# A change to a kernel

A Trainium2 kernel in raw Bass. Each change is traced through the code before it is run; then its result is given, and at the end why.

## The inputs

From the reference program:

~~~python
D_MODEL = 1024
BATCH = 1
SEQ = 1024
DEPTH = 1
DEC_BATCH = 8
DEC_SEQ = 8
PAST_LEN = 4096
PAGE_SIZE = 128
ATTN_HEADS = 4
QK_DIM = 64
V_DIM = 2 * QK_DIM
ATTN_WIDTH = ATTN_HEADS * V_DIM
QK_COLS = ATTN_HEADS * 2 * QK_DIM
ROT_DIM = QK_DIM // 4
ROPE_THETA = 500000.0
Q_BLOCK = 128
RG_WIDTH = D_MODEL - ATTN_WIDTH
RG_BLOCKS = 8
RG_BLOCK_W = RG_WIDTH // RG_BLOCKS
RG_C = 8.0
CONV_WIDTH = 4
MIX_WIDTH = ATTN_WIDTH + RG_WIDTH
IN_WIDTH = 2 * QK_COLS + ATTN_WIDTH + 2 * RG_WIDTH
PEER_HEADS = 8
PEER_KEYS = 128
PEER_EXPERTS = PEER_KEYS * PEER_KEYS
PEER_TOPK = 16
PEER_QHALF = 128
PEER_BLOCK = 128
PLE_DIM = 256
LN_EPS = 1e-5
DEEPNORM_ALPHA = (2.0 * DEPTH) ** 0.25
DEEPNORM_BETA = (8.0 * DEPTH) ** -0.25
kernel_name = 'hybrid_diffattn_rglru_peer_step'
~~~

The reference program's inputs, by name, type and shape:

~~~text
x_prompt: float32 [1, 1024, 1024]
x_sample: float32 [8, 8, 1024]
p_prompt: float32 [1, 1, 1024, 256]
p_sample: float32 [1, 8, 8, 256]
cache_k: float32 [1, 320, 128, 4, 128]
cache_v: float32 [1, 320, 128, 4, 128]
state_h: float32 [1, 8, 512]
state_conv: float32 [1, 8, 3, 512]
page_table: int32 [8, 32]
w_in: float32 [1, 1024, 2560]
lambda_q1: float32 [1, 64]
lambda_k1: float32 [1, 64]
lambda_q2: float32 [1, 64]
lambda_k2: float32 [1, 64]
subln_g: float32 [1, 128]
conv_w: float32 [1, 4, 512]
conv_b: float32 [1, 512]
rg_wa: float32 [1, 8, 64, 64]
rg_ba: float32 [1, 512]
rg_wx: float32 [1, 8, 64, 64]
rg_bx: float32 [1, 512]
rg_lambda: float32 [1, 512]
w_out: float32 [1, 1024, 1024]
ln1_g: float32 [1, 1024]
ln1_b: float32 [1, 1024]
peer_wq: float32 [1, 1024, 2048]
peer_keys: float32 [1, 8, 2, 128, 128]
peer_u: float32 [1, 16384, 1024]
peer_v: float32 [1, 16384, 1024]
ln2_g: float32 [1, 1024]
ln2_b: float32 [1, 1024]
ple_w: float32 [1, 256, 1024]
ple_gate_w: float32 [1, 1024, 1024]
ple_gate_b: float32 [1, 1024]
~~~

## The kernel

This version passes the check below. Parts that the changes do not touch are left out, as marked.

~~~python
import math
from contextlib import ExitStack
import concourse.bass as bass
from concourse import mybir
F32 = mybir.dt.float32
I32 = mybir.dt.int32
U32 = mybir.dt.uint32
ALU = mybir.AluOpType
ACT = mybir.ActivationFunctionType
AX_X = mybir.AxisListType.X
P = 128
D = 1024
KC = D // P
SEQ = 1024
NT = SEQ // P
DB, DS = 8, 8
SR = DB * DS
# ... lines 18 to 26 left out
CW = 4
PH, PK, TOPK = 8, 128, 16
NGT = 4
NDT = NT - NGT
NR = 3
NSC = 3
GB = 32
PLE = 256
EPS = 1e-5
ALPHA = 2.0 ** 0.25
# ... lines 37 to 42 left out
        self.eng, self.sem, self.n = eng, sem, 0
    def add(self, ins):
        ins.then_inc(self.sem, 1)
        self.n += 1
# ... lines 47 to 56 left out
def program(nc, a, o):
# ... lines 58 to 64 left out
        def sem(name):
            sems.append(nc.alloc_semaphore(name=name))
            return sems[-1]
# ... lines 68 to 73 left out
    with top:
        sb, _, sem = maker(top)
        ident = sb("ident", [P, P])
# ... lines 77 to 90 left out
        wq = sb("wq", [P, KC, 2 * PH * PK])
# ... lines 92 to 99 left out
        with ExitStack() as c1:
            sb1, _, _ = maker(c1)
# ... lines 102 to 107 left out
            with ExitStack() as c2:
                sb2, _, sem2 = maker(c2)
# ... lines 110 to 125 left out
            sb1, _, sem1 = maker(c1)
# ... lines 127 to 141 left out
def constants(nc, a, maker, ident, nlam, g_row, causal, smask, cbase, hmask, sel, rgp, hba, sp4, rope, ahead):
    with ExitStack() as ctx:
        sb, ps, sem = maker(ctx)
# ... lines 145 to 158 left out
        with nc.Block() as block:
            @block.sync
            def _(sp):
# ... lines 162 to 174 left out
            def _(pool):
# ... lines 176 to 186 left out
            def _(pe):
# ... lines 188 to 192 left out
            def _(act):
# ... lines 194 to 200 left out
            def _(dve):
# ... lines 202 to 249 left out
def projection(nc, a, o, maker, ident, rgp, hba, sp4, rope, qTs, kTs, mixS, mixR, kT, qT, v_all,
               w_in, s_w, xrow, s_x, spare):
    with ExitStack() as ctx:
        sb, ps, sem = maker(ctx)
        wab = sb("wab", [P, 2, RC, P])
        xT = spare[:, D:2 * D].rearrange("p (k t) -> p k t", k=KC)
# ... lines 256 to 275 left out
        B = [ps(f"p_bank{n}") for n in range(8)]
        s_rg = sem("s_rg")
        s_zero = sem("s_zero")
        s_st = sem("s_st")
# ... lines 280 to 287 left out
        with nc.Block() as block:
            @block.sync
            def _(sp):
# ... lines 291 to 324 left out
            def _(pool):
# ... lines 326 to 331 left out
            def _(pe):
# ... lines 333 to 390 left out
                def states_out(src_x, src_h, G, n):
                    L = src_x.shape[3] - (CW - 1)
# ... lines 393 to 423 left out
            def _(act):
# ... lines 425 to 429 left out
                def rg_tail(t, R, L, dec_t):
                    G = R // L
# ... lines 432 to 497 left out
            def _(dve):
# ... lines 499 to 504 left out
                def rg_tail(t, R, L, dec_t, inp_t, hb_t, y_dst):
                    G = R // L
# ... lines 507 to 534 left out
                def conv(t, R, L, xr_t, carry):
                    G = R // L
# ... lines 537 to 613 left out
def prompt_attention(nc, maker, ident, nlam, g_row, causal, kT, qT, v_all, mixA, spare, ahead, zeros, gate_d, s_gz):
    with ExitStack() as ctx:
        sb, ps, sem = maker(ctx)
        NQ = 4
# ... lines 618 to 629 left out
        TB = [ps(f"a_t{n}") for n in range(2)]
        OB = [ps(f"a_o{n}") for n in range(2)]
# ... lines 632 to 638 left out
        def wait(eng, sm, value):
            if not isinstance(value, int) or value > 0:
                eng.wait_ge(sm, value)
# ... lines 642 to 649 left out
        with nc.Block() as block:
            @block.sync
            def _(sp):
# ... lines 653 to 659 left out
            def _(pool):
# ... lines 661 to 678 left out
            def _(pe):
                def scores(hd, i):
                    G = hd * NT + i
# ... lines 682 to 719 left out
            def _(act):
                def exps(hd, i):
                    G = hd * NT + i
# ... lines 723 to 728 left out
                def turned(hd, k):
                    wait(act, s["o"], hd * NT + k - 1)
                    for g, js in enumerate(blocks(k)):
                        act.wait_ge(s["t"], hd * NG + groups[k] - len(blocks(k)) + g + 1)
                        act.activation(wT[k % 2][:, 4 * g:4 * g + len(js), :],
                                       TB[g][:, 0:len(js) * P].rearrange("p (j q) -> p j q", q=P),
                                       ACT.Copy).then_inc(s["te"], 1)
# ... lines 736 to 756 left out
            def _(dve):
# ... lines 758 to 765 left out
                def join(hd, k):
# ... lines 767 to 771 left out
                    wait(dve, s["t"], hd * NG + groups[k - 2] if k > 1 else
# ... lines 773 to 800 left out
class LayerNorm:
# ... lines 802 to 808 left out
    def deviation(self, act, n, R):
        act.wait_ge(self.s_var, n + 1)
        act.activation(self.sd[0:R, 1:2], self.sd[0:R, 0:1], ACT.Sqrt).then_inc(self.s_sd, 1)
    def run(self, dve, ch, n, R, r):
        ch.sync()
        for h in range(2):
            ch.add(dve.bn_stats(self.st[0:R, h, :], r[0:R, h * 512:h * 512 + 512]))
        ch.sync()
        ch.add(dve.bn_aggr(self.mv[0:R, :], self.st[0:R, :, :]))
        ch.sync()
        dve.tensor_scalar(self.sd[0:R, 0:1], self.mv[0:R, 1:2], EPS, None, ALU.add).then_inc(self.s_var, 1)
        dve.wait_ge(self.s_sd, n + 1)
        ch.add(dve.reciprocal(self.sd[0:R, 2:3], self.sd[0:R, 1:2]))
        ch.sync()
        ch.add(dve.tensor_scalar(r[0:R, :], r[0:R, :], self.mv[0:R, 0:1], self.sd[0:R, 2:3],
                                 ALU.subtract, ALU.mult))
        ch.sync()
        ch.add(dve.tensor_tensor(r[0:R, :], r[0:R, :], self.g[0:R, :], ALU.mult))
        ch.sync()
        return dve.tensor_tensor(r[0:R, :], r[0:R, :], self.b[0:R, :], ALU.add)
# ... lines 829 to 834 left out
def prompt_mix(nc, a, maker, mixA, mixR, x1_d, w_out, g1, b1, s_wo, ahead):
    with ExitStack() as ctx:
        sb, ps, sem = maker(ctx)
        mc = [sb(f"mc{n}", [P, KC, P]) for n in range(2)]
        res = [sb(f"res{n}", [P, D]) for n in range(2)]
        B = [[ps(f"m_b{n}{h}") for h in range(2)] for n in range(2)]
        ln = LayerNorm(sb, sem, "ln1", g1, b1)
        s_res = [sem(f"s_m_res{n}") for n in range(2)]
        s_st = [sem(f"s_m_st{n}") for n in range(2)]
        names = ("c", "mm", "sum", "x1", "ch", "tick")
        s = {n: sem("s_m_" + n) for n in names}
        with nc.Block() as block:
            @block.sync
            def _(sp):
# ... lines 849 to 851 left out
                def store(g, n):
                    sp.wait_ge(s["x1"], 2 * g + n + 1)
                    sp.dma_start(rows(x1_d, (2 * g + n) * P, P), res[n][:]).then_inc(s_st[n], 16)
                    sp.wait_ge(s_st[n], 16 * g + 16)
# ... lines 856 to 868 left out
            def _(pool):
# ... lines 870 to 878 left out
            def _(pe):
                def tile(T, n):
                    pe.wait_ge(s["c"], T + 1)
                    if not isinstance(T, int):
                        pe.wait_ge(s["sum"], T - 1)
# ... lines 884 to 887 left out
            def _(act):
                pairs(act, lambda T, n: ln.deviation(act, T, P))
            @block.vector
            def _(dve):
                ch = Chain(dve, s["ch"])
                dve.wait_ge(s_wo, 16 * (KC + 2))
                with dve.Fori(0, NT // 2) as g:
                    for n in range(2):
                        dve.wait_ge(s_res[n], 16 * g + 16)
                        dve.wait_ge(s["mm"], 2 * g + n + 1)
                        for h in range(2):
                            part = res[n][:, h * 512:h * 512 + 512]
                            last = dve.scalar_tensor_tensor(out=part, in0=part, scalar=ALPHA, in1=B[n][h][:],
                                                            op0=ALU.mult, op1=ALU.add)
                            if h == 0:
                                ch.add(last)
                        last.then_inc(s["sum"], 1)
                        dve.wait_ge(s["sum"], 2 * g + n + 1)
                        ln.run(dve, ch, 2 * g + n, P, res[n]).then_inc(s["x1"], 1)
# ... lines 907 to 913 stand in the diff
    UN, NOH, NPB = 4, 2, 3
    NC = 4 * TOPK + (TOPK - 4) * 4
    NBAT = 2 * PH
    GP = 4
    NG = NPG // GP
    KEYS = PAST + DS
    HS = PH * SR // P
    NSTEP = NGT * PH + HS
    NPOS = NSTEP * TOPK
    with ExitStack() as ctx:
        sb, ps, sem = maker(ctx)
        def carver(flat):
            room = [0]
            def carve(shape):
                n = math.prod(shape[1:])
                part = flat[0:shape[0], room[0]:room[0] + n]
                room[0] += n
                if len(shape) == 2:
                    return part
                if len(shape) == 3:
                    return part.rearrange("p (a b) -> p a b", a=shape[1])
                return part.rearrange("p (a b c) -> p a b c", a=shape[1], b=shape[2])
            return carve
# ... lines 937 to 944 left out
        e_room = sb("e_room", [P, 4 * D])
        w_room = sb("w_room", [P, 8 * D])
# ... lines 947 to 961 left out
        ident2 = sb("ident2", [P, SR])
# ... lines 963 to 965 left out
        carve = carver(k_room)
        keysT = carve([P, 2 * PH, PK])
        qTt = [carve([P, 2, DT]) for n in range(2)]
        carve = carver(e_room)
# ... lines 970 to 976 left out
        carve = carver(wq[:].rearrange("p k n -> p (k n)")[:, 4 * D + NR * KC * 2 * PK:])
# ... lines 978 to 981 left out
        sc2, cand = carve([P, 2, PK]), carve([P, UN, NC])
# ... lines 983 to 989 left out
        carve = carver(w_room)
        pg = [carve([P, GP, AW]) for n in range(2)] + [
            u_room[:, NOH:, :].rearrange("p n d -> p (n d)").rearrange("p (g d) -> p g d", g=GP)]
        kTp = carve([P, H, GP * P])
        qst, kst = carve([P, H, H * DS]), carve([P, H, DS])
        wTs = carve([P, GP * H * DS])
        wTn = carve([DS, H * DS])
        vnew = carve([DS, AW])
        oP = carve([P, DB, VD])
        oS = oP[0:H * DS]
        w_out = w_room.rearrange("p (k n) -> p k n", k=KC)
        x1S = w_room[:, 0:KC * SR].rearrange("p (k t) -> p k t", k=KC)
        ln = LayerNorm(sb, sem, "ln1s", xb[0], facc0)
        room = wq[:].rearrange("p k n -> p (k n)")
        room = carver(room[:, 4 * D:])
        Ud = [room([P, D]) for n in range(NUD)]
        facc = [facc0, room([P, D])]
        UT = [room([P, KC, P]) for n in range(2)]
        G = [room([P, NDT, 4, P]) for n in range(2)]
        gA = [room([P, DT]) for n in range(2)]
        Vd = [w_room[:, n * D:(n + 1) * D] for n in range(NVD)]
        acc = k_room[:, 0:NDT * D].rearrange("p (m d) -> p m d", m=NDT)
# ... lines 1012 to 1023 stand in the diff
        TQ, AQ, OQ = B[2:4], B[4:6], (B[0:2], B[6:8])
        s_u = [sem(f"s_u{n}") for n in range(NU)]
        s_v = [sem(f"s_v{n}") for n in range(NV)]
        s_ud = [sem(f"s_ud{n}") for n in range(NUD)]
        s_vd = [sem(f"s_vd{n}") for n in range(NVD)]
        s_g = [sem(f"s_g{n}") for n in range(2)]
        s_gs = [sem(f"s_gs{n}") for n in range(NSC)]
        s_gst = [sem(f"s_gst{n}") for n in range(2)]
        s_xn = [sem(f"s_xn{n}") for n in range(2 * UN)]
# ... lines 1033 to 1040 stand in the diff
                 "fs", "wo", "mm", "sum", "nsq", "nsd", "on", "ot", "x1", "xg", "xst", "xs", "gb", "w2", "x2",
                 "xSt", "xSa", "xSd", "pp", "pT", "tp", "xT", "z", "l", "zr", "lr", "tg", "y",
                 "fold", "jp", "jT", "oh1", "oh2", "oh3", "sq", "gq", "ge", "dx", "xp", "xpa", "xpd",
                 "dT", "dTe", "dA", "dge", "dW", "dO", "dadd", "ufree", "vfree", "gg", "w")
        s = {n: sem("s_e_" + n) for n in names}
        def wait(eng, sm, value):
            if value > 0:
                eng.wait_ge(sm, value)
        def turned(bank, R):
            return bank[:].rearrange("p (c t) -> p c t", c=4)[:, :, 0:R]
        def tile_at(n):
            return NGT + n if n < NDT else n - NDT
        def load_xn(eng, n):
            eng.dma_start(xn[n], rows(x1_d, tile_at(n) * P, P)).then_inc(s_xn[n], 16)
        def x_turn_pe(pe, n):
            pe.wait_ge(s_xn[n], 16)
            for r, (bank, done) in enumerate(((B[0], "xTa"), (B[3], "xTd"))):
                wait(pe, s[done], n)
                for c in range(4):
                    k = 4 * r + c
                    last = pe.transpose(bank[:, c * P:c * P + P], xn[n][:, k * P:k * P + P], ident[:])
                last.then_inc(s["xt"], 1)
        def x_turn_act(act, n):
            i = n % UN
            act.wait_ge(s["xt"], 2 * n + 1)
            act.activation(x1T[n // UN][:, 0:4, i * P:i * P + P], turned(B[0], P), ACT.Copy).then_inc(s["xTa"], 1)
        def x_turn_dve(dve, n):
            i = n % UN
            dve.wait_ge(s["xt"], 2 * n + 2)
            dve.tensor_copy(x1T[n // UN][:, 4:8, i * P:i * P + P], turned(B[3], P)).then_inc(s["xTd"], 1)
        def keys_pe(pe, t):
            if t == 0:
                pe.wait_ge(s["kr"], 32)
            wait(pe, s["kte"], t - 1)
# ... lines 1075 to 1078 left out
        def keys_act(act, t):
            act.wait_ge(s["kt"], t + 1)
            act.activation(keysT[:, 4 * t:4 * t + 4, :], B[1 + t % 2][:].rearrange("p (c n) -> p c n", c=4),
                           ACT.Copy).then_inc(s["kte"], 1)
        def q_pe(pe, e, y):
# ... lines 1084 to 1090 left out
            if k == 0:
                wait(pe, s["qe"], 2 * (e - 1) + m + 1)
# ... lines 1093 to 1096 left out
        def q_act(act, e, m):
            act.wait_ge(s["q"], 2 * e + m + 1)
            wait(act, s["sc"], 2 * (e - 2) + 2)
            act.activation(qTt[e % 2][:, m, :], B[m][:], ACT.Copy).then_inc(s["qe"], 1)
# ... lines 1101 to 1115 left out
        def sample_q_act(act, b):
            act.wait_ge(s["qs"], UN * (b + 1))
            act.wait_ge(s["sc"], 2 * (NBAT - 2) + 2)
            act.activation(qTt[NBAT % 2][:, b, :], B[b][:], ACT.Copy).then_inc(s["qe"], 1)
        def score_pe(pe, e, r):
            pe.wait_ge(s["qe"], 2 * e + 2)
            wait(pe, s["sce"], 2 * e + r)
# ... lines 1123 to 1135 left out
        def score_act(act, e, r):
            R = P
            act.wait_ge(s["sc"], 2 * e + r + 1)
            wait(act, s["rk"], e - 1)
            act.activation(sc[e % 2][0:R, 2 * r:2 * r + 2, :, :].rearrange("p u m k -> p (u m k)"), B[2][0:R, :],
                           ACT.Copy).then_inc(s["sce"], 1)
# ... lines 1142 to 1170 left out
        def rank_place_dve(dve, ch, e):
# ... lines 1172 to 1175 left out
            wait(dve, s["ex"], e)
            dve.tensor_tensor(dts[0:R], ts[0:R], ts[0:R, :, 0:1].to_broadcast(shape), ALU.subtract).then_inc(s["dts"], 1)
# ... lines 1178 to 1189 left out
        def rank_index_dve(dve, ch, e, n):
# ... lines 1191 to 1197 left out
            dst = i12d[n][:, :, e // 2, :] if e < NBAT and e % 2 == 0 else i12[0:R, n]
# ... lines 1199 to 1209 left out
        def rank_gate_dve(dve, ch, e):
            R = P
            h, group = e // 2, e % 2
            if e == NBAT:
                dst, ids = gt_all[:, NGT, 0:UN, :], idx_all[:, NGT, 0:UN, :]
            elif group == 0:
                dst, ids = gd[:, :, h, :], idf[:]
            else:
                dst, ids = gt_all[:, 0:NGT, h, :], idx_all[:, 0:NGT, h, :]
# ... lines 1219 to 1507 left out
        def quad_act(act, q):
# ... lines 1509 to 1513 left out
            dst = gst[b % 2].rearrange("p (e t) -> p e t", t=GB)[:, :, 4 * n:4 * n + 4]
# ... lines 1515 to 1601 left out
        def refill(act, f):
            act.dma_start(ring[f % NR], head_of(a, (f + NR) % PH)).then_inc(s_wq[f % NR], 16)
# ... lines 1604 to 1667 left out
        def load_u(sp, c):
            wait(sp, s["dT"], 2 * (c - NUD) + 2)
            src = a["peer_u"].rearrange("(p c) d -> p c d", c=PK)[:, c, :]
            sp.dma_start(Ud[c % NUD], src).then_inc(s_ud[c % NUD], 16)
        def load_v(sp, c):
            wait(sp, s["dO"], 2 * NDT * (c // 4 - 1))
            src = a["peer_v"].rearrange("(p c) d -> p c d", c=PK)[:, c, :]
            sp.dma_start(Vd[c % NVD], src).then_inc(s_vd[c % NVD], 16)
        def load_g(sp, n):
            wait(sp, s["dW"], 4 * (n - 1))
# ... lines 1678 to 1681 left out
            dst = G[n % 2][:, NSC, :, :].rearrange("p c t -> p (c t)").rearrange("p (b c t) -> p b c t", c=4, t=GB)
            sp.dma_start(dst, src).then_inc(s_g[n % 2], 16)
            for m in range(NSC):
                if n == 0:
                    sp.wait_ge(s_gs[m], 16 * PH * TOPK)
                src = gate_d[m].rearrange("(p c) t -> p c t", c=PK)[:, 4 * n:4 * n + 4, :]
                sp.dma_start(G[n % 2][:, m, :, :], src).then_inc(s_g[n % 2], 16)
        def dense_turn_pe(pe, c):
            pe.wait_ge(s_ud[c % NUD], 16 * (c // NUD + 1))
            for r in range(2):
                wait(pe, s["dTe"], 2 * (c - 1) + r + 1)
# ... lines 1693 to 1696 left out
        def dense_turn_act(act, c):
            wait(act, s["dA"], c - 1)
            for r in range(2):
                act.wait_ge(s["dT"], 2 * c + r + 1)
                act.activation(UT[c % 2][:, 4 * r:4 * r + 4, :], TQ[r][:].rearrange("p (k e) -> p k e", k=4),
                               ACT.Copy).then_inc(s["dTe"], 1)
        def dense_meet_pe(pe, c):
            pe.wait_ge(s["dTe"], 2 * c + 2)
            wait(pe, s["dge"], c - 1)
# ... lines 1706 to 1708 left out
        def dense_gelu_act(act, c):
            wait(act, s["dW"], c - 1)
            act.wait_ge(s["dA"], c + 1)
            act.activation(gA[c % 2], AQ[c % 2][:, 0:DT], ACT.Gelu_apprx_tanh).then_inc(s["dge"], 1)
        def dense_gate_dve(dve, c):
            n = c // 4
            if c % 4 == 0:
                dve.wait_ge(s_g[n % 2], 16 * NDT * (n // 2 + 1))
                wait(dve, s["dO"], 2 * NDT * (n - 1))
            dve.wait_ge(s["dge"], c + 1)
# ... lines 1719 to 1723 left out
            dve.tensor_tensor(WT[n % 2][:, c % 4, at:].rearrange("p (b t) -> p b t", t=GB),
                              gA[c % 2][:, at:].rearrange("p (b t) -> p b t", t=GB), hot[:, :, c % 4, :],
                              ALU.mult).then_inc(s["dW"], 1)
        def dense_weigh_pe(pe, n, m):
            i = n * NDT + m
            if m == 0:
                pe.wait_ge(s["dW"], 4 * n + 4)
                for c in range(4 * n, 4 * n + 4):
                    pe.wait_ge(s_vd[c % NVD], 16 * (c // NVD + 1))
            for b in range(2):
                wait(pe, s["dadd"], 2 * (i - 2) + b + 1)
# ... lines 1735 to 1737 left out
                last.then_inc(s["dO"], 1)
        def dense_add_dve(dve, n, m):
            i = n * NDT + m
            for b in range(2):
                dve.wait_ge(s["dO"], 2 * i + b + 1)
                wait(dve, s["dadd"], 2 * (i - NDT) + b + 1)
                part = acc[:, m, b * 512:b * 512 + 512]
                if i < NDT:
# ... lines 1746 to 1751 stand in the diff
        def slot_pe(pe, x):
            if x + 1 < NCH:
                dense_turn_pe(pe, x + 1)
            if x < NCH:
                dense_meet_pe(pe, x)
            if weighed(x):
                dense_weigh_pe(pe, *weighed(x))
        def slot_act(act, x):
            if x + 1 < NCH:
                dense_turn_act(act, x + 1)
            if x < NCH:
                dense_gelu_act(act, x)
        def slot_dve(dve, x, p):
            if p == 0 and 0 <= x - 1 < NCH:
                dense_gate_dve(dve, x - 1)
            if p == 1 and weighed(x - 1):
                dense_add_dve(dve, *weighed(x - 1))
        def slot_sp(sp, x):
            if x + NUD < NCH:
                load_u(sp, x + NUD)
            if x % 4 in (1, 2) and 0 < x // 4 < NGR:
                for c in range(2):
                    load_v(sp, x // 4 * 4 + 2 * (x % 4 - 1) + c)
            if x % 4 == 1 and x // 4 + 1 < NGR:
                load_g(sp, x // 4 + 1)
        def gather_tile(k):
            return (k // PH, k % PH) if k < NGT * PH else (NGT, k - NGT * PH)
        def gather_pool(pool, x):
            if x < NPOS:
                t, h = gather_tile(x // TOPK)
                j = x % TOPK
                wait(pool, s["ufree"], x - NU + 1)
# ... lines 1784 to 1787 left out
            if 0 <= y < NPOS:
                t, h = gather_tile(y // TOPK)
                j = y % TOPK
                wait(pool, s["vfree"], y - NV + 1)
# ... lines 1792 to 1794 left out
        def meet_dve(dve, x):
            k, j = x // TOPK, x % TOPK
            t = k // PH
            if k % PH == 0 and j == 0:
                dve.wait_ge(s_xb[t % 2], 16 * (t // 2 + 1 + (t == NGT)))
            dve.wait_ge(s_u[x % NU], 16 * (x // NU + 1))
            dve.tensor_tensor_reduce(u[x % NU], u[x % NU], xb[t % 2][:], 1.0, 0.0, ALU.mult, ALU.add,
                                     act16[k % 2][:, j:j + 1]).then_inc(s["ufree"], 1)
        def gelu_act(act, k):
            wait(act, s["w"], k - 1)
            act.wait_ge(s["ufree"], TOPK * (k + 1))
            act.activation(gi[k % 2][:], act16[k % 2][:], ACT.Gelu_apprx_tanh).then_inc(s["gg"], 1)
        def gates_dve(dve, k):
            t, h = gather_tile(k)
            dve.wait_ge(s["gg"], k + 1)
            wait(dve, s["vfree"], TOPK * (k - 1))
            dve.tensor_tensor(w16[k % 2][:], gi[k % 2][:], gt_all[:, t, h, :], ALU.mult).then_inc(s["w"], 1)
            dve.wait_ge(s["w"], k + 1)
        def weigh_dve(dve, y):
            k, j = y // TOPK, y % TOPK
            t = k // PH
            w = w16[k % 2][:, j:j + 1]
            dst = facc[t % 2][:]
            dve.wait_ge(s_v[y % NV], 16 * (y // NV + 1))
            if k % PH == 0 and j == 0:
                wait(dve, s_fst[t % 2], 16 * (t // 2))
                dve.tensor_scalar(dst, v[y % NV], w, None, ALU.mult).then_inc(s["vfree"], 1)
            else:
                dve.wait_ge(s["vfree"], y)
                dve.scalar_tensor_tensor(out=dst, in0=v[y % NV], scalar=w, in1=dst,
                                         op0=ALU.mult, op1=ALU.add).then_inc(s["vfree"], 1)
        def load_x(sp, t):
            wait(sp, s["ufree"], TOPK * PH * (t - 1))
            if t < NGT:
                sp.dma_start(xb[t % 2][:], rows(x1_d, t * P, P)).then_inc(s_xb[t % 2], 16)
            else:
                for h in range(2):
                    sp.dma_start(xb[t % 2][h * SR:(h + 1) * SR, :], rows(x1_d, SEQ, SR)).then_inc(s_xb[t % 2], 16)
        def store_f(sp, t):
# ... lines 1834 to 1918 stand in the diff
                for b in range(2):
# ... lines 1920 to 1984 stand in the diff
                def rows_between(G):
                    if G == 1:
                        for n in range(2, UN):
                            load_xn(sp, n)
# ... lines 1989 to 2002 left out
                sp.dma_start(ln.g[0:SR, :], a["ln1_g"].to_broadcast([SR, D])).then_inc(s["xg"], 16)
                sp.dma_start(ln.b[0:SR, :], a["ln1_b"].to_broadcast([SR, D])).then_inc(s["xg"], 16)
# ... lines 2005 to 2013 left out
                sp.wait_ge(s["qs"], PH)
# ... lines 2015 to 2023 left out
            def _(pool):
# ... lines 2025 to 2029 left out
                for h in range(PH):
                    scatter_pool(pool, h)
            @block.tensor
            def _(pe):
# ... lines 2034 to 2036 left out
            def _(act):
# ... lines 2038 to 2041 left out
            def _(dve):
                ch = Chain(dve, s["ch"])
                dve.wait_ge(s["zero"], 2)
                ch.add(dve.tensor_tensor(ident2[:], ident[:, 0:SR], ident[:, SR:P], ALU.add))
                ch.add(dve.tensor_scalar(first[:], iota[:, 0:TOPK], float(TOPK), None, ALU.mult))
                ch.add(dve.tensor_scalar(first2[:], iota[:, 0:TOPK], 4.0, 48.0, ALU.mult, ALU.add))
                ch.sync()
                ch.add(dve.tensor_tensor(first[:], first[:], first2[:], ALU.min))
# ... lines 2050 to 2085 stand in the diff
                    gather_pool(pool, x)
# ... lines 2087 to 2147 stand in the diff
    "page_table": (1, DB * NPG), "w_in": (D, IN), "lambda_q1": (1, QK), "lambda_k1": (1, QK),
    "lambda_q2": (1, QK), "lambda_k2": (1, QK), "subln_g": (1, VD), "conv_w": (CW, RW), "conv_b": (1, RW),
    "rg_wa": (8, 64, 64), "rg_ba": (1, RW), "rg_wx": (8, 64, 64), "rg_bx": (1, RW), "rg_lambda": (1, RW),
    "w_out": (D, D), "ln1_g": (1, D), "ln1_b": (1, D), "peer_wq": (D, 2 * PH * PK),
    "peer_keys": (PH * 2 * PK, P), "peer_u": (PK * PK, D), "peer_v": (PK * PK, D),
    "ln2_g": (1, D), "ln2_b": (1, D), "ple_w": (PLE, D), "ple_gate_w": (D, D), "ple_gate_b": (1, D),
# ... lines 2154 to 2181 left out
    for name, shape, _ in _OUTS:
# ... lines 2183 to 2186 left out
~~~

## The check

Each version is built for the chip and then run in the instruction-level simulator with its race detector on. The run must end, and the outputs must be finite and agree with the reference within bounds. A version can fail by a data race, a semaphore race, a deadlock, NaN or inf, wrong values, a read of memory that it has not written, or a refusal by the build. The simulator fills memory that was never written with NaN and refuses most reads of bytes that still belong to an earlier tile. The race detector takes semaphore waits and drains, with what follows from them, as order. Queue order serves between TensorE's matmuls and transposes, except in the row-tile case below; on another engine it does not order a compute instruction's write after an earlier compute instruction's read, whatever the distance. It also counts as data races, when nothing orders them, two engines on one PSUM bank and 32-partition quadrant, reads included; two matmuls from different row tiles of one tiling mode into one bank and quadrant; and two Pool instructions in which different Q7 cores both read or both write the same 16 partitions, the cores being counted from each operand's start partition. A wait on an engine's compute instruction covers its earlier compute instructions. Most reads of SBUF or PSUM bytes last written under another tensor's name are refused, padding included.

## Change 1, to the kernel above

~~~diff
--- before.py
+++ after.py
@@ -907,7 +907,7 @@
                     ch.restart()
 def peer(nc, a, o, maker, ident, cbase, smask, hmask, sel, g_row, qTs, kTs, mixS, x1_d, ffn_d, gate_d, hot_d, s_gz, wq, ring, s_wq):
     NU, NV, NUD, NVD = 4, 8, 3, 8
-    LAG, WEIGH, SLOT = 7, 5, 4
+    LAG, WEIGH = 7, 5
     DT = NDT * P
     NCH = PK
     NGR = NCH // 4
@@ -1012,12 +1012,12 @@
         WT = [e_room[:, n * 4 * DT:(n + 1) * 4 * DT].rearrange("p (c t) -> p c t", c=4) for n in range(2)]
         wg = wq[:, :, 0:D]
         wp = wq[:, 0:2, D:2 * D]
-        g2, b2, gb = [wq[:, n, D:2 * D] for n in (2, 4, 7)]
-        x2T = wq[:, 5, D:2 * D].rearrange("p (k t) -> p k t", k=KC)
+        gb, b2, g2 = [wq[:, n, D:2 * D] for n in (2, 4, 7)]
         carve = carver(wq[:, 6, D:2 * D])
-        pr, prT = [carve([P, PLE]) for n in range(2)], carve([P, PLE // P, P])
-        x2 = [w_room[:, n * D:(n + 1) * D] for n in range(2)]
-        f = [w_room[:, n * D:(n + 1) * D] for n in range(2, 4)]
+        pr, prT = [carve([P, PLE]) for n in range(3)], carve([P, PLE // P, P])
+        x2 = [w_room[:, n * D:(n + 1) * D] for n in (0, 2, 4)]
+        f = [w_room[:, n * D:(n + 1) * D] for n in (1, 3, 5)]
+        x2T = [e_room[:, n * D:(n + 1) * D].rearrange("p (k t) -> p k t", k=KC) for n in range(2)]
         ln2 = LayerNorm(sb, sem, "ln2", g2, b2)
         B = [ps(f"e_b{n}") for n in range(8)]
         ACC, QB, TB, KB, SB_, OB = B[0:2], B[2], B[3], B[4:6], B[6], B[7]
@@ -1033,8 +1033,8 @@
         s_xb = [sem(f"s_xb{n}") for n in range(2)]
         s_fst = [sem(f"s_fst{n}") for n in range(2)]
         s_pg = [sem(f"s_pg{n}") for n in range(NPB)]
-        s_in = [sem(f"s_in{n}") for n in range(2)]
-        s_st = [sem(f"s_st{n}") for n in range(2)]
+        s_in = [sem(f"s_in{n}") for n in range(3)]
+        s_st = [sem(f"s_st{n}") for n in range(3)]
         names = ("kr", "kt", "kte", "zero", "const", "xt", "xTa", "xTd", "q", "qe", "qs", "sc", "sce", "rk",
                  "tk", "dts", "ex", "pt", "pgfree", "ktp", "ktpe", "S", "Se", "qst", "sn", "mx", "sx", "cj",
                  "wt", "wte", "wn", "wne", "vn", "O", "Oe", "ch", "tick", "atick", "ptick", "stick",
@@ -1746,6 +1746,10 @@
                     dve.tensor_copy(part, OQ[i % 2][b][:]).then_inc(s["dadd"], 1)
                 else:
                     dve.tensor_tensor(part, part, OQ[i % 2][b][:], ALU.add).then_inc(s["dadd"], 1)
+        def chunk_at(at):
+            return 3 * at // 13
+        def start_of(x):
+            return (13 * x + 2) // 3
         def weighed(x):
             n, m = (x - WEIGH) // 4, (x - WEIGH) % 4
             return (n, m) if 0 <= n < NGR and m < NDT else None
@@ -1834,85 +1838,113 @@
             sp.wait_ge(s["vfree"], TOPK * PH * (t + 1))
             sp.dma_start(rows(ffn_d, t * P, P), facc[t % 2][:]).then_inc(s_fst[t % 2], 16)
         PC = PLE // P
-        Z, L, XB = KB, [SB_, OB], [QB, TB]
-        ORDER = [t for t in range(NGT - 1)] + [t for t in range(NGT, NT - 1)] + [NGT - 1, NT - 1, NT]
+        Z, L, XB, PB = KB, [SB_, OB], [QB, TB], B[0]
+        ORDER = [t for t in range(NGT - 1)] + [t for t in range(NGT, NT)] + [NGT - 1, NT]
+        NQ = len(ORDER)
+        def rows_at(q):
+            return P if ORDER[q] < NT else SR
         def out_load(sp, q):
-            T, n = ORDER[q], q % 2
-            R = P if T < NT else SR
-            if T < NGT:
-                sp.wait_ge(s_fst[T % 2], 16 * (T // 2 + 1))
+            T, n = ORDER[q], q % 3
+            R = rows_at(q)
             src, at = (a["p_prompt"], T * P) if T < NT else (a["p_sample"], 0)
             sp.dma_start(x2[n][0:R, :], rows(x1_d, T * P, R)).then_inc(s_in[n], 16)
-            if T < NGT:
+            if T < NGT - 1:
+                sp.wait_ge(s_fst[T % 2], 16 * (T // 2 + 1))
                 sp.dma_start(f[n][0:R, :], rows(ffn_d, T * P, R)).then_inc(s_in[n], 16)
+            if q == 0:
+                sp.wait_ge(s["dW"], NCH)
             sp.dma_start(pr[n][0:R, :], rows(src, at, R)).then_inc(s_in[n], 16)
         def out_store(sp, q):
-            T, n = ORDER[q], q % 2
-            R = P if T < NT else SR
+            T, n = ORDER[q], q % 3
+            R = rows_at(q)
             dst, at = (o["y_prompt"], T * P) if T < NT else (o["y_sample"], 0)
             sp.wait_ge(s["y"], q + 1)
             sp.dma_start(rows(dst, at, R), f[n][0:R, :]).then_inc(s_st[n], 16)
-            sp.wait_ge(s_st[n], 16 * (q // 2 + 1))
+        def out_stored(sp, q):
+            sp.wait_ge(s_st[q % 3], 16 * (q // 3 + 1))
         def loaded(q):
-            return sum(48 if ORDER[p] < NGT else 32 for p in range(q % 2, q + 1, 2))
-        def out_turn_p_pe(pe, T, R):
-            n = T % 2
-            if T == 0:
+            return sum(48 if ORDER[p] < NGT - 1 else 32 for p in range(q % 3, q + 1, 3))
+        def out_turn_pe(pe, q):
+            R, n = rows_at(q), q % 3
+            if q == 0:
                 pe.wait_ge(s["dTe"], 2 * NCH)
-                pe.wait_ge(s["dge"], NCH)
-            pe.wait_ge(s_in[n], loaded(T))
-            pe.wait_ge(s["xT"], 2 * T)
-            for c in range(PC):
-                last = pe.transpose(XB[0][:, c * P:c * P + R], pr[n][0:R, c * P:c * P + P], ident[0:R, 0:R])
-            last.then_inc(s["pp"], 1)
-        def out_turn_pe(pe, T, R):
-            n = T % 2
-            pe.wait_ge(s["x2"], T + 1)
-            pe.wait_ge(s["pT"], T + 1)
+                pe.wait_ge(s["dO"], 2 * NDT * (NGR - 1))
+            pe.wait_ge(s["x2"], q + 1)
+            wait(pe, s["xT"], 2 * q)
             for h in range(2):
                 for c in range(4):
                     k = 4 * h + c
                     last = pe.transpose(XB[h][:, c * P:c * P + R], x2[n][0:R, k * P:k * P + P], ident[0:R, 0:R])
                 last.then_inc(s["tp"], 1)
-        def out_p_pe(pe, T, R):
-            if T == 0:
-                pe.wait_ge(s["w2"], 16 * 9)
+        def out_turn_act(act, q):
+            R = rows_at(q)
+            if q == 0:
+                act.wait_ge(s["dO"], 2 * NDT * (NGR - 1))
+            wait(act, s["z"], 2 * (q - 1))
+            for h in range(2):
+                act.wait_ge(s["tp"], 2 * q + h + 1)
+                act.activation(x2T[q % 2][:, 4 * h:4 * h + 4, 0:R], turned(XB[h], R), ACT.Copy).then_inc(s["xT"], 1)
+        def out_turn_p_pe(pe, q):
+            R, n = rows_at(q), q % 3
+            if q == 0:
                 pe.wait_ge(s["dadd"], 2 * NGR * NDT)
-            pe.wait_ge(s["pT"], T + 1)
-            pe.wait_ge(s["lr"], T)
+            pe.wait_ge(s_in[n], loaded(q))
+            wait(pe, s["pT"], q)
+            for c in range(PC):
+                last = pe.transpose(PB[:, c * P:c * P + R], pr[n][0:R, c * P:c * P + P], ident[0:R, 0:R])
+            last.then_inc(s["pp"], 1)
+        def out_turn_p_act(act, q):
+            R = rows_at(q)
+            act.wait_ge(s["pp"], q + 1)
+            wait(act, s["l"], q)
+            act.activation(prT[:, :, 0:R], PB[:, 0:PC * P].rearrange("p (c t) -> p c t", c=PC)[:, :, 0:R],
+                           ACT.Copy).then_inc(s["pT"], 1)
+        def out_p_pe(pe, q):
+            R = rows_at(q)
+            pe.wait_ge(s["pT"], q + 1)
+            wait(pe, s["lr"], q)
             for h in range(2):
                 for k in range(PC):
                     last = pe.matmul(L[h][0:R, :], prT[:, k, 0:R], wp[:, k, h * 512:h * 512 + 512],
                                      start=(k == 0), stop=(k == PC - 1))
             last.then_inc(s["l"], 1)
-        def out_z_pe(pe, T, R, h):
-            if h == 0:
-                pe.wait_ge(s["xT"], 2 * T + 2)
-                pe.wait_ge(s["zr"], T)
+        def out_z_pe(pe, q, h):
+            R = rows_at(q)
+            if q == 0 and h == 0:
+                pe.wait_ge(s["dge"], NCH)
+                pe.wait_ge(s["w2"], 16 * 9)
+            pe.wait_ge(s["xT"], 2 * q + 2)
+            wait(pe, s["zr"], 2 * (q - 1) + h + 1)
             for k in range(KC):
-                last = pe.matmul(Z[h][0:R, :], x2T[:, k, 0:R], wg[:, k, h * 512:h * 512 + 512],
+                last = pe.matmul(Z[h][0:R, :], x2T[q % 2][:, k, 0:R], wg[:, k, h * 512:h * 512 + 512],
                                  start=(k == 0), stop=(k == KC - 1))
             last.then_inc(s["z"], 1)
-        def out_turn_p_act(act, T, R):
-            act.wait_ge(s["pp"], T + 1)
-            act.activation(prT[:, :, 0:R], XB[0][:, 0:PC * P].rearrange("p (c t) -> p c t", c=PC)[:, :, 0:R],
-                           ACT.Copy).then_inc(s["pT"], 1)
-        def out_turn_act(act, T, R):
-            for h in range(2):
-                act.wait_ge(s["tp"], 2 * T + h + 1)
-                act.activation(x2T[:, 4 * h:4 * h + 4, 0:R], turned(XB[h], R), ACT.Copy).then_inc(s["xT"], 1)
-        def out_gate_act(act, T, R):
-            act.wait_ge(s["zr"], T + 1)
-            act.activation(f[T % 2][0:R], f[T % 2][0:R], ACT.Tanh, scale=0.5).then_inc(s["tg"], 1)
-        def out_norm_dve(dve, ch, T, R):
-            n = T % 2
-            if T == 0:
+        def out_sample_pe(pe):
+            pe.wait_ge(s["vfree"], NPOS)
+            pe.wait_ge(s["pT"], NQ - 1)
+            for b in range(2):
+                last = pe.matmul(ACC[b][0:SR, :], ident2[:], facc[NGT % 2][:, b * 512:b * 512 + 512],
+                                 start=True, stop=True)
+            last.then_inc(s["fs"], 1)
+        def out_gate_act(act, q):
+            R = rows_at(q)
+            act.wait_ge(s["zr"], 2 * q + 2)
+            act.activation(f[q % 3][0:R], f[q % 3][0:R], ACT.Tanh, scale=0.5).then_inc(s["tg"], 1)
+        def out_norm_dve(dve, ch, q):
+            R, n, T = rows_at(q), q % 3, ORDER[q]
+            if q == 0:
                 dve.wait_ge(s["gb"], 48)
-            dve.wait_ge(s_in[n], loaded(T))
-            t = ORDER[T]
-            if t < NT:
-                ch.add(dve.scalar_tensor_tensor(out=x2[n][0:R], in0=x2[n][0:R], scalar=ALPHA,
-                                                in1=f[n][0:R] if t < NGT else acc[:, t - NGT, :],
+            dve.wait_ge(s_in[n], loaded(q))
+            if T < NGT - 1:
+                other = f[n][0:R]
+            elif T == NGT - 1:
+                dve.wait_ge(s["vfree"], NGT * PH * TOPK)
+                other = facc[T % 2][:]
+            elif T < NT:
+                dve.wait_ge(s["dadd"], 2 * NGR * NDT)
+                other = acc[:, T - NGT, :]
+            if T < NT:
+                ch.add(dve.scalar_tensor_tensor(out=x2[n][0:R], in0=x2[n][0:R], scalar=ALPHA, in1=other,
                                                 op0=ALU.mult, op1=ALU.add))
             else:
                 dve.wait_ge(s["fs"], 1)
@@ -1920,65 +1952,26 @@
                     part = x2[n][0:R, b * 512:b * 512 + 512]
                     ch.add(dve.scalar_tensor_tensor(out=part, in0=part, scalar=ALPHA, in1=ACC[b][0:R, :],
                                                     op0=ALU.mult, op1=ALU.add))
-            ln2.run(dve, ch, T, R, x2[n]).then_inc(s["x2"], 1)
-        def out_bias_dve(dve, T, R):
-            dve.wait_ge(s["z"], 2 * T + 2)
-            for h in range(2):
-                last = dve.tensor_tensor(f[T % 2][0:R, h * 512:h * 512 + 512], Z[h][0:R, :],
-                                         gb[0:R, h * 512:h * 512 + 512], ALU.add)
-            last.then_inc(s["zr"], 1)
-        def out_gate_dve(dve, T, R):
-            n = T % 2
-            dve.wait_ge(s["tg"], T + 1)
-            dve.wait_ge(s["l"], T + 1)
+            ln2.run(dve, ch, q, R, x2[n]).then_inc(s["x2"], 1)
+        def out_bias_dve(dve, q, h):
+            R, n = rows_at(q), q % 3
+            if h == 0:
+                dve.wait_ge(s["x2"], q + 1)
+            dve.wait_ge(s["z"], 2 * q + h + 1)
+            dve.tensor_tensor(f[n][0:R, h * 512:h * 512 + 512], Z[h][0:R, :], gb[0:R, h * 512:h * 512 + 512],
+                              ALU.add).then_inc(s["zr"], 1)
+        def out_gate_dve(dve, q):
+            R, n = rows_at(q), q % 3
+            dve.wait_ge(s["tg"], q + 1)
+            dve.wait_ge(s["l"], q + 1)
             for h in range(2):
                 part = f[n][0:R, h * 512:h * 512 + 512]
                 last = dve.scalar_tensor_tensor(out=part, in0=part, scalar=1.0, in1=L[h][0:R, :],
                                                 op0=ALU.add, op1=ALU.mult)
             last.then_inc(s["lr"], 1)
-            dve.wait_ge(s["lr"], T + 1)
+            dve.wait_ge(s["lr"], q + 1)
             dve.scalar_tensor_tensor(out=f[n][0:R], in0=f[n][0:R], scalar=0.5, in1=x2[n][0:R],
                                      op0=ALU.mult, op1=ALU.add).then_inc(s["y"], 1)
-        def half_steps(h, j):
-            return 2 * h + j // 8 - 1, j % 8
-        def out_pe(pe):
-            def side(h, j):
-                T, at = half_steps(h, j)
-                if 0 <= T < NT:
-                    if at == 0:
-                        out_turn_p_pe(pe, T, P)
-                        out_turn_pe(pe, T, P)
-                    if at == 1:
-                        out_p_pe(pe, T, P)
-                    if at == 2:
-                        out_z_pe(pe, T, P, 0)
-                    if at == 5:
-                        out_z_pe(pe, T, P, 1)
-            return side
-        def out_act(act):
-            def side(h, j):
-                T, at = half_steps(h, j)
-                if at == 3 and T + 1 < NT:
-                    ln2.deviation(act, T + 1, P)
-                if 0 <= T < NT:
-                    if at == 0:
-                        out_turn_p_act(act, T, P)
-                        out_turn_act(act, T, P)
-                    if at == 6:
-                        out_gate_act(act, T, P)
-            return side
-        def out_dve(dve, ch):
-            def side(h, j):
-                T, at = half_steps(h, j)
-                if at == 3 and T + 1 < NT:
-                    out_norm_dve(dve, ch, T + 1, P)
-                if 0 <= T < NT:
-                    if at == 6:
-                        out_bias_dve(dve, T, P)
-                    if at == 7:
-                        out_gate_dve(dve, T, P)
-            return side
-        none = lambda h, j: None
         with nc.Block() as block:
             @block.sync
             def _(sp):
@@ -2050,36 +2043,40 @@
                 for x in range(SLOTS):
                     first_dve(dve, ch, x)
                 ch.restart()
-        END = (NPOS + TOPK + LAG + TOPK - 1) // TOPK
-        OUT_AT = (SLOT * (NCH + WEIGH + 1) - 1) // TOPK
+        END = NPOS + TOPK + LAG
+        LAST = NCH + WEIGH - 1
+        NORM_AT = {LAST - 3 + n: n for n in range(2)}
+        TAIL = start_of(LAST)
         with nc.Block() as block:
             @block.sync
             def _(sp):
                 for x in range(NCH):
                     slot_sp(sp, x)
                     for t in range(1, NGT):
-                        if x == (TOPK * PH * t + 12) // SLOT:
+                        if x == chunk_at(TOPK * PH * t + 12):
                             load_x(sp, t + 1)
-                        if x == (TOPK * (PH * t + 1) + 8) // SLOT:
+                        if x == chunk_at(TOPK * (PH * t + 1) + 8):
                             store_f(sp, t - 1)
-                sp.wait_ge(s["dW"], NCH)
-                sp.wait_ge(s["dO"], 2 * NGR * NDT)
+                sp.wait_ge(s["dO"], 2 * NDT * (NGR - 1))
                 out_load(sp, 0)
+                sp.dma_start(g2, a["ln2_g"].to_broadcast([P, D])).then_inc(s["gb"], 16)
+                sp.dma_start(b2, a["ln2_b"].to_broadcast([P, D])).then_inc(s["gb"], 16)
                 out_load(sp, 1)
-                for name, dst in (("ln2_g", g2), ("ln2_b", b2), ("ple_gate_b", gb)):
-                    sp.dma_start(dst, a[name].to_broadcast([P, D])).then_inc(s["gb"], 16)
                 sp.dma_start(wp, a["ple_w"].rearrange("(k p) n -> p k n", p=P)).then_inc(s["w2"], 16)
                 wv = a["ple_gate_w"].rearrange("(k p) n -> p k n", p=P)
                 for k in range(KC):
                     sp.dma_start(wg[:, k, :], wv[:, k, :]).then_inc(s["w2"], 16)
-                store_f(sp, NGT - 1)
-                for q in range(2, NT):
-                    out_store(sp, q - 2)
+                sp.dma_start(gb, a["ple_gate_b"].to_broadcast([P, D])).then_inc(s["gb"], 16)
+                sp.wait_ge(s["dO"], 2 * NDT * NGR)
+                out_load(sp, 2)
+                for q in range(3, NQ):
+                    out_store(sp, q - 3)
+                    out_stored(sp, q - 3)
                     out_load(sp, q)
-                out_store(sp, NT - 2)
-                out_load(sp, NT)
-                out_store(sp, NT - 1)
-                out_store(sp, NT)
+                for q in range(NQ - 3, NQ):
+                    out_store(sp, q)
+                for q in range(NQ - 3, NQ):
+                    out_stored(sp, q)
             @block.gpsimd
             def _(pool):
                 for x in range(NPOS + 12 + LAG):
@@ -2087,61 +2084,79 @@
             @block.tensor
             def _(pe):
                 dense_turn_pe(pe, 0)
-                out = out_pe(pe)
-                for k in range(END):
-                    for j in range(TOPK):
-                        at = TOPK * k + j
-                        if at % SLOT == 0:
-                            slot_pe(pe, at // SLOT)
-                        if k >= OUT_AT:
-                            out(k - OUT_AT, j)
-                pe.wait_ge(s["vfree"], NPOS)
-                for b in range(2):
-                    last = pe.matmul(ACC[b][0:SR, :], ident2[:], facc[NGT % 2][:, b * 512:b * 512 + 512],
-                                     start=True, stop=True)
-                last.then_inc(s["fs"], 1)
-                out_turn_p_pe(pe, NT, SR)
-                out_p_pe(pe, NT, SR)
-                out_turn_pe(pe, NT, SR)
-                out_z_pe(pe, NT, SR, 0)
-                out_z_pe(pe, NT, SR, 1)
+                for x in range(LAST):
+                    slot_pe(pe, x)
+                out_turn_pe(pe, 0)
+                slot_pe(pe, LAST)
+                out_z_pe(pe, 0, 0)
+                out_turn_p_pe(pe, 0)
+                for q in range(NQ):
+                    if q:
+                        out_z_pe(pe, q, 0)
+                    out_p_pe(pe, q)
+                    if q == NQ - 3:
+                        out_sample_pe(pe)
+                    if q + 1 < NQ:
+                        out_turn_pe(pe, q + 1)
+                        out_turn_p_pe(pe, q + 1)
+                    out_z_pe(pe, q, 1)
             @block.scalar
             def _(act):
                 dense_turn_act(act, 0)
-                out = out_act(act)
-                for k in range(END):
-                    for j in range(TOPK):
-                        at = TOPK * k + j
-                        if at % SLOT == 0:
-                            slot_act(act, at // SLOT)
-                            if j < SLOT and 1 <= k <= NSTEP:
-                                gelu_act(act, k - 1)
-                        if k >= OUT_AT:
-                            out(k - OUT_AT, j)
-                out_turn_p_act(act, NT, SR)
-                ln2.deviation(act, NT, SR)
-                out_turn_act(act, NT, SR)
-                out_gate_act(act, NT, SR)
+                for at in range(TAIL + 1):
+                    x = chunk_at(at)
+                    if at == start_of(x):
+                        slot_act(act, x)
+                        if x in NORM_AT:
+                            ln2.deviation(act, NORM_AT[x], P)
+                    if at % TOPK == 2 and 1 <= at // TOPK:
+                        gelu_act(act, at // TOPK - 1)
+                out_turn_act(act, 0)
+                out_turn_p_act(act, 0)
+                for k in range(TAIL // TOPK - (TAIL % TOPK < 2), NSTEP):
+                    gelu_act(act, k)
+                for q in range(NQ):
+                    if q + 1 < NQ:
+                        out_turn_act(act, q + 1)
+                        out_turn_p_act(act, q + 1)
+                    if q + 2 < NQ:
+                        ln2.deviation(act, q + 2, rows_at(q + 2))
+                    out_gate_act(act, q)
             @block.vector
             def _(dve):
                 ch = Chain(dve, s["ch"])
-                out = out_dve(dve, ch)
-                for k in range(END):
-                    for j in range(TOPK):
-                        x = TOPK * k + j
-                        if x < NPOS:
-                            meet_dve(dve, x)
-                        slot_dve(dve, x // SLOT, x % SLOT)
-                        y = x - TOPK - LAG
-                        if 0 <= y < NPOS:
-                            if y % TOPK == 0:
-                                gates_dve(dve, y // TOPK)
-                            weigh_dve(dve, y)
-                        if k >= OUT_AT:
-                            out(k - OUT_AT, j)
-                out_norm_dve(dve, ch, NT, SR)
-                out_bias_dve(dve, NT, SR)
-                out_gate_dve(dve, NT, SR)
+                def position(x):
+                    if x < NPOS:
+                        meet_dve(dve, x)
+                    y = x - TOPK - LAG
+                    if 0 <= y < NPOS:
+                        if y % TOPK == 0:
+                            gates_dve(dve, y // TOPK)
+                        weigh_dve(dve, y)
+                left = iter(range(TAIL + 1, END))
+                def positions(n):
+                    for x in [next(left, END) for _ in range(n)]:
+                        if x < END:
+                            position(x)
+                for at in range(TAIL + 1):
+                    x = chunk_at(at)
+                    if at == start_of(x) and x in NORM_AT:
+                        out_norm_dve(dve, ch, NORM_AT[x])
+                    slot_dve(dve, x, at - start_of(x))
+                    position(at)
+                for x in (LAST - 1, LAST):
+                    dense_add_dve(dve, *weighed(x))
+                positions(2)
+                for q in range(NQ):
+                    out_bias_dve(dve, q, 0)
+                    positions(2)
+                    if q + 2 < NQ:
+                        out_norm_dve(dve, ch, q + 2)
+                    positions(2)
+                    out_bias_dve(dve, q, 1)
+                    positions(1)
+                    out_gate_dve(dve, q)
+                    positions(1)
 _ROWS = {
     "x_prompt": (SEQ, D), "x_sample": (SR, D), "p_prompt": (SEQ, PLE), "p_sample": (SR, PLE),
     "cache_k": None, "cache_v": None, "state_h": (DB, RW), "state_conv": (DB * (CW - 1), RW),
~~~

### Trace

1. Hunks in order.
- H1: `SLOT` removed.
- H2: `gb, b2, g2` now `wq` rows 2, 4, 7 (columns D:2D); `pr` has three buffers in row 6; `x2` is `w_room` slots 0, 2, 4, `f` slots 1, 3, 5; `x2T` is two buffers in `e_room[0:2D]`.
- H3: three `s_in` and three `s_st`.
- H4: `chunk_at`, `start_of`.
- H5: `PB = B[0]`; new `ORDER`; `out_*` functions reindexed by `q % 3`, with new waits on dW, dO, dadd, z, l, zr, vfree, x2; `out_sample_pe` added.
- H6: bias per half, `zr` raised twice per tile; `out_pe/act/dve` removed.
- H7: `END`, `LAST`, `NORM_AT`, `TAIL`; SP tail reordered.
- H8: PE, ACT and DVE programs rewritten.

2. Numbers. NDT=4, DT=512, NCH=128, NGR=32, HS=4, NSTEP=36, NPOS=576, END=599, LAST=132, TAIL=1718//3=572, NORM_AT={129:0, 130:1}. ORDER=[0,1,2,4,5,6,7,3,8], NQ=9. `start_of`: 129→559, 130→564, 131→568, 132→572. Totals: dO=256, dadd=256, dW=128, dTe=256. `weighed` gives (31,0) at x=129 through (31,3) at x=132.

3. Address map in `wq` (row length 2048, flat offsets). The carver starts at 4096: `Ud` 4096–7168, `facc[1]` 7168–8192, `UT` 8192–10240, `G` 10240–14336, `gA` 14336–15360. The column range D:2D of row n is n·2048+1024 onward:
- `gb` 5120–6144 = `Ud[1]`
- `b2` 9216–10240 = `UT[1]`
- `g2` 15360–16384, above `gA`
- `pr` 13312–14080 and `prT` 14080–14336, inside `G[1]`; 3·256+256=1024 fills the row half exactly.
- `wg[:, k, :]` is k·2048 to k·2048+1024: k=2 `Ud[0]`, k=3 `Ud[2]`, k=4 `UT[0]`, k=5 `G[0]`, k=6 `G[1]`, k=7 `gA`. `facc[1]` is untouched.

4. SP tail against dense readers. SP waits `dO>=248`, the end of group 30, done in PE slot 128. `out_load(0)` writes `x2[0]`, `f[0]` = `Vd[0]`, `Vd[1]`; group 30 (chunks 120–123) read `Vd[0..3]`, group 31 reads `Vd[4..7]`. `out_load(1)` writes slots 2 and 3. Slots 4 and 5 come after `dO>=256`. Closed.
`out_load(0)` also waits `dW>=128` before `pr`, and every later DMA issues behind that wait. dW=128 follows `dge>=128`, which follows `dA>=128`, which follows `dTe>=256`, which follows all dT. So readers of `Ud`, `UT`, `gA` are ordered before `b2`, `gb`, `wg`; `G` is read on DVE up to the instruction raising dW=128.

5. `x2T` overlays `WT[0]` (`e_room[0:2048]`), last read by group 30. `out_turn_act` waits `dO>=248` at q=0. Reuse: q=2 waits `z>=2`, both halves of tile 0. `WT[1]` is separate.

6. Who waits for `gb`, count 48, and when is it issued? `out_norm_dve(0)` sits at at=559 and waits `gb>=48` and `s_in[0]>=48`. SP issues the third `gb` DMA after `out_load(1)` (wait `s_fst[1]>=16`, stored in the loop) and the `w2` DMAs, before `dO>=256`. SP needs dW=128: `dense_gate_dve(127)` runs at x=128, p=0, at=555, before 559. SP needs dO=248 from PE slot 128: weigh (30,3), i=123, waits dadd≥243/244 from i=121, added by DVE at x=127, p=1. No cycle. The SP loop: `load_x(4)` at x=chunk_at(396)=91 waits ufree 384, and DVE needs it at at=512; `store_f(2)` at x=94 waits vfree 384, reached at at=406. DVE's chunk there is 93 and its loads were issued earlier. For t=1: `store_f(0)` at x=35 waits vfree 128 (at=150, chunk 34). Closed.

7. PE, ACT, DVE around LAST. PE slot 131 (i=126) waits dadd 249/250 from i=124, added at at=565 after `out_norm_dve(1)` at 564, whose deviation ACT issues at 564. `out_turn_pe(0)` waits x2≥1. Slot 132 (i=127) waits dadd 251/252, added at 569. The DVE loop ends at x=132, p=0; the explicit pair adds `weighed(131)` and `weighed(132)`, giving 256. Each add occurs once.

8. Gelu coverage. The ACT loop issues `gelu_act(k)` at at=16(k+1)+2 up to 562, k=34. The tail range is `35 - (12<2)` = 35 to 36: k=35, waiting ufree≥576 and w≥34. DVE `positions` runs 573–574, bias(0,0), 575–576, so meet 575 precedes `out_norm_dve(2)`, which waits deviation(2), issued by ACT after gelu(35). bias(0,0) needs z≥1, needing xT≥2 from ACT before gelu(35). ACT's `out_turn_p_act(0)` needs pp≥1, needing dadd 256, done before bias. ACT then `out_turn_act(1)` needs tp from PE after `out_p_pe(0)`, needing pT≥1, x2≥2 and xT≥2. Closed. `gates_dve(35)` at position 583 finds gg=36.

9. Positions by q. After 573–574: q0 575–580, q1 581–586, q2 587–592, q3 593–598. vfree=576 after q3. `out_norm_dve(7)` (T=3, in q=5) waits vfree≥512, met at position 534, and reads `facc[1]`, no longer overwritten. The sample tile uses `facc[0]`; its first write waits `s_fst[0]>=32`, from `store_f(2)`. Dropping `store_f(3)` removes an `s_fst[1]` increment no printed wait needs.

10. Triple buffers. norm(q+2) waits `s_in`; SP loads q≥3 after store q−3 completes, needing y≥q−2. norm(3) is in DVE q=1, after gate(0). `loaded`: slot 0 48, 80, 112; slot 1 48, 80, 112; slot 2 48, 80, 112; the DMA counts match, one load set in flight per semaphore. `pr[n]` rewrite: y(q−3) follows l, pT, pp of that tile. `x2[n]` PE readers: y follows tg, zr, z, xT, tp. Bias overwrites `f[n]` after `x2>=q+1`, covering the norm read. For q≥3 the earlier store of `f[n]` is ordered through SP's wait and `s_in`.

11. PSUM banks.
- XB=B2,B3 (TQ): q=0 waits dTe 256; later `xT>=2q`.
- Z=B4,B5 (AQ): `dge>=128`; later zr 2(q−1)+h+1, the same half's read. The halves are different banks.
- L=B6,B7 (OQ[1]) and PB=B0 (OQ[0]): `out_turn_p_pe(0)` waits dadd 256, and `out_p_pe(0)` follows via pT. L reuse waits `lr>=q`.
- `out_p_pe(0)` reads `wp` after the `w2` wait in `out_z_pe(0,0)`.
- `prT` rewrite waits `l>=q`.

12. Does `ACC` (B0,B1) collide with `PB`? PE at q=6: `out_p_pe(6)` waited pT≥7, then `out_sample_pe` waits `pT>=NQ-1`=8. pT reaches 8 only with `out_turn_p_act(7)`: counts are q+1, so turn_p_act(0)→1, …, (7)→8. That instruction waits `pp>=8`. pp=8 comes from `out_turn_p_pe(7)`. In PE's program `q == NQ - 3` is q=6, and `out_sample_pe` is written before `out_turn_pe(7)` and `out_turn_p_pe(7)` in that trip. At that point PE has issued turn_p for q=0 to 6, so pp=7. PE blocks on pT≥8, ACT blocks on pp≥8, which only PE raises after the blocked wait. No other line increments pp or pT in the printed code. The cycle is certain on every schedule.

13. Had it passed, `out_turn_p_pe(7)` would write B0 over `ACC[0]` with no wait on the DVE read in norm(8); this lies behind the blocked wait and is never reached.

14. Weighing. Steps 4–11 close the accesses reached before PE's q=6 trip, though lines left out (first-block users of `g2`'s bytes, `hot`) are not printed. The first fault on the printed lines is the PE–ACT cycle on pT and pp in step 12; the run is forecast to stop there as a deadlock.

Verdict before the run: it deadlocks (chance of passing: 2 in 100).

### Result

The version deadlocked.

~~~text
DeadlockException: Deadlock detected!
simulate(): machine quiescent with 26 timeline(s) still parked — deadlock:
  core 0 I-21763: parked on SemWait { wait: SyncWait { sync_type: semaphore, id: 226, ant_name: Some("s_e_y"), wait_mode: sem_ge_imm, wait_value: Some(7), wait_reg: None }, receive_overhead_ns: 0 }
  core 0 I-30763: parked on SemWait { wait: SyncWait { sync_type: semaphore, id: 218, ant_name: Some("s_e_pT"), wait_mode: sem_ge_imm, wait_value: Some(8), wait_reg: None }, receive_overhead_ns: 29 }
  core 0 I-32067: parked on SemWait { wait: SyncWait { sync_type: semaphore, id: 219, ant_name: Some("s_e_tp"), wait_mode: sem_ge_imm, wait_value: Some(15), wait_reg: None }, receive_overhead_ns: 8 }
  core 0 I-36535: parked on SemWait { wait: SyncWait { sync_type: semaphore, id: 199, ant_name: Some("s_e_fs"), wait_mode: sem_ge_imm, wait_value: Some(1), wait_reg: None }, receive_overhead_ns: 7 }
[cut]
~~~

## Trying a fix

Step 12 found this fault. The parked `s_e_pT` >= 8 is `out_sample_pe` on PE in trip 6; `s_e_tp` >= 15 is `out_turn_act(7)`, `s_e_fs` >= 1 is `out_norm_dve(8)`, and `s_e_y` >= 7 is `out_store(6)`. All follow from it; the rest of the message is cut.

~~~diff
--- before.py
+++ after.py
@@ -2095,9 +2095,9 @@
                         out_z_pe(pe, q, 0)
                     out_p_pe(pe, q)
-                    if q == NQ - 3:
-                        out_sample_pe(pe)
                     if q + 1 < NQ:
                         out_turn_pe(pe, q + 1)
                         out_turn_p_pe(pe, q + 1)
+                    if q == NQ - 3:
+                        out_sample_pe(pe)
                     out_z_pe(pe, q, 1)
             @block.scalar
~~~

`out_turn_p_pe(7)` now raises pp to 8 first, so ACT can raise pT to 8. That wait also covers ACT's read of B0 before `ACC[0]` is written. `out_turn_p_pe(8)` follows `out_turn_pe(8)`, whose wait `x2` >= 9 covers the read of `ACC` in `out_norm_dve(8)`. `fs` still comes before `out_p_pe(7)` needs `lr` >= 7. The remaining risk is a fault in the last trips or in left-out lines; it weighs little. Chance of passing: 88 in 100.

The patched version passed the check.

The run confirms that `pT` reaches 8 and that the last trips end without a race; the patched version was not run on a chip. Moving the call cures the fault, and `out_sample_pe` stays in the loop. The sample matmuls now queue behind the q=7 transposes. Lowering the wait to 7 in the old place would need a further wait before `out_turn_p_pe(7)` writes B0.

## Why change 1 failed

The rule comes from the code: a wait is never met when its increment depends on a later instruction of the waiting engine. Before the change the sample matmuls stood after PE's whole loop and waited only `vfree` ≥ NPOS. They had no `pT` wait, because the p transposes went to `XB[0]` (`QB`), not to a bank of `ACC`.

A chip would hang too (not run): the Trainium skill, "Debugging Trainium Hangs", lists unsatisfiable semaphore waits among the causes of hangs.

The trace in hindsight. Step 12 decided it: PE waits `pT` ≥ 8 before issuing the work for q=7. One link is false: "ACT blocks on pp≥8". ACT parks earlier, in `out_turn_act(7)`, on `tp` ≥ 15 with `tp` at 14. Step 14's "cycle on pT and pp" is therefore a cycle on `pT` and `tp`.

The patched version lacks step 13's second fault: `out_turn_p_pe(7)` precedes the `ACC` write, and `x2` ≥ 9 guards `out_turn_p_pe(8)`. Step 14 left open the first-block users of `g2`'s bytes and `hot`. The patched version keeps those accesses unchanged and passes, which settles that doubt for the simulator.

To carry over. When a one-off step with its own wait is placed inside a hand-pipelined loop, compute the trip that raises the awaited count, follow every wait that precedes that increment on the producing engine, and check that the waiting engine has already issued what those waits need.
